# A change to a kernel

A Trainium2 kernel in raw Bass. Each change is traced through the code before it is run; then its result is given, and at the end why.

## The inputs

From the reference program:

~~~python
D_MODEL = 1024
BATCH = 1
SEQ = 512
DEPTH = 1
DEC_BATCH = 8
DEC_SEQ = 16
PAST_LEN = 512
CHUNK = 64
N_MEM = 256
EPS = 1e-6
GDN_HEADS = 4
GDN_DK = 128
GDN_DV = 128
GDN_CONV = 4
GDN_QK = GDN_HEADS * GDN_DK
GDN_V = GDN_HEADS * GDN_DV
GDN_CONV_DIM = 2 * GDN_QK + GDN_V
SC_DIM = 256
SC_GROUPS = 4
SC_CONV = 3
SB_HEADS = 4
SB_DH = 64
SB_W = SB_HEADS * SB_DH
SB_BLOCK = 128
D_MIX = GDN_V + SC_DIM + SB_W
IN_SIZES = (GDN_QK, GDN_QK, GDN_V, GDN_V, GDN_HEADS, GDN_HEADS,
            SC_DIM, SC_DIM, SC_DIM, SB_W, SB_W, SB_W)
D_IN = 2 * GDN_QK + 2 * GDN_V + 2 * GDN_HEADS + 3 * SC_DIM + 3 * SB_W
MEM_HEADS = 4
MEM_DH = 128
MEM_W = MEM_HEADS * MEM_DH
D_FF = 2816
FFN_CONV = 3
kernel_name = "hybrid_streaming_encoder_step"
F32 = jnp.float32
~~~

The reference program's inputs, by name, type and shape:

~~~text
x_prompt: float32 [1, 512, 1024]
x_sample: float32 [8, 16, 1024]
mem_prompt: float32 [1, 256, 1024]
state_gdn: float32 [1, 8, 4, 128, 128]
cache_gdn_conv: float32 [1, 8, 3, 1536]
cache_sc_conv: float32 [1, 8, 2, 256]
cache_sb_k: float32 [1, 8, 512, 4, 64]
cache_sb_v: float32 [1, 8, 512, 4, 64]
cache_mem_k: float32 [1, 8, 256, 4, 128]
cache_mem_v: float32 [1, 8, 256, 4, 128]
cache_ffn_conv: float32 [1, 8, 2, 2816]
norm_mix_g: float32 [1, 1024]
w_in: float32 [1, 1024, 3592]
gdn_conv_w: float32 [1, 4, 1536]
gdn_A_log: float32 [1, 4]
gdn_dt_bias: float32 [1, 4]
gdn_norm_g: float32 [1, 128]
sc_conv_w: float32 [1, 3, 256]
sc_norm_g: float32 [1, 256]
sb_norm_g: float32 [1, 256]
w_mix_out: float32 [1, 1024, 1024]
norm_mem_g: float32 [1, 1024]
mem_in_norm_g: float32 [1, 1024]
w_mq: float32 [1, 1024, 512]
w_mk: float32 [1, 1024, 512]
w_mv: float32 [1, 1024, 512]
mq_norm_g: float32 [1, 128]
mk_norm_g: float32 [1, 128]
w_mo: float32 [1, 512, 1024]
norm_ffn_g: float32 [1, 1024]
w_gate: float32 [1, 1024, 2816]
w_up: float32 [1, 1024, 2816]
ffn_conv_w: float32 [1, 3, 2816]
w_down: float32 [1, 2816, 1024]
~~~

## The kernel

This version passes the check below. Parts that the changes do not touch are left out, as marked.

~~~python
import concourse.bass as bass
from concourse import mybir
from contextlib import ExitStack
import math
F32 = mybir.dt.float32
F32R = mybir.dt.float32r
ALU = mybir.AluOpType
ACT = mybir.ActivationFunctionType
AX = mybir.AxisListType
P = 128
D_MODEL, SEQ, DEC_BATCH, DEC_SEQ, PAST_LEN = 1024, 512, 8, 16, 512
KD = D_MODEL // P
TOK = SEQ + DEC_BATCH * DEC_SEQ
PT = SEQ // P
NT = TOK // P
HALF = TOK // 2
# ... lines 17 to 29 left out
BLK = 2048
# ... lines 31 to 44 left out
ARENA = 16512
R0 = ARENA
R1 = R0 + NT * D_MODEL * 4
R2 = R1 + 2 * KD * TOK * 4
RF = R2 + 5 * BLK * 4
R3 = R2 + 6 * BLK * 4
CQ = R3 + 16 * TOK * 4
# ... lines 52 to 59 left out
R5 = R3 + FT * TOK * 4
MEMV = R5 + NT * 2048 + 2 * TOK * 4 + HEADS * N_MEM * 4
def hybrid_step(nc, A, O):
    ctx = ExitStack()
    with ctx:
        at_r5 = [R5]
        def at(name, shape, offset, dt=F32):
            return nc.alloc_sbuf_tensor_at(name, shape, dt, offset=offset)
# ... lines 68 to 78 left out
        xres = at("xres", [P, NT, D_MODEL], R0)
# ... lines 80 to 82 left out
        scr = [at(f"scr{n}", [P, HEADS, P], R0 + 2048 * n) for n in range(10)]
        att_a = [at(f"att_a{n}", [P, 640], R0 + 5152 * n) for n in range(DEEP)]
        att_m = [at(f"att_m{n}", [P, 648], R0 + 5152 * n + 2560 if n < 3 else MEMV) for n in range(DEEP)]
        att_t = [t[:, 0:640] for t in att_m]
        hhi = at("hhi", [P, KD, TOK], R1, F32R)
        hlo = at("hlo", [P, KD, TOK], R1 + KD * TOK * 4, F32R)
        junk_mk = at("junk_mk", [P, HEADS, P], R3)
        SLOT = (EARLY, EARLY + 4096, EARLY + 8192, MEMV - 4096, RF, RF + 4096,
                R3 + 12 * TOK * 4, R3 + 12 * TOK * 4 + 4096)
        kTs = [at(f"kTs{n}", [P, 2, 512], SLOT[(0, 1, 4, 5)[n % 4]]) for n in range(DEC_BATCH)]
        vraw = [at(f"vraw{n}", [P, 4, 256], SLOT[(2, 3, 6, 7)[n % 4]]) for n in range(DEC_BATCH)]
        qbl = at("qbl", [P, 2, DEC_BATCH, 32], EARLY + 12288)
        ovs = [at(f"ovs{n}", [P, P], EARLY + 14336 + 512 * n) for n in range(2)]
        XT = [at(f"XT{n}", [P, HEADS, P], EARLY + TILE * n) for n in range(NT)]
        qkD = [at(f"qkD{n}", [P, HEADS, P], EARLY + TILE * (NT + n) if n < 2 else RF + TILE * (n - 2)) for n in range(NT)]
        LT = [at(f"LT{n}", [P, HEADS, P], R5 + TILE * n) for n in range(NT)]
        BT = TILE // 2
        XTb = [at(f"XTb{n}", [P, HEADS, BLOCK], R0 + TILE * (1, 1, 3, 3, 5)[n] + BT * (n % 2)) for n in range(NT)]
        Xb = [at(f"Xb{n}", [P, HEADS, BLOCK], R0 + TILE * (7, 7, 9, 9, 5)[n] + BT * (n % 2 if n < PT else 1)) for n in range(NT)]
        lmb = [at(f"lmb{n}", [P, HEADS, BLOCK], CQ + BT * ((n + 8) % LM_RING)) for n in range(LM_RING)]
        stS = at("stS", [P, DEC_BATCH, HEADS, P], R1 + 20480)
        stP = [at(f"stP{n}", [P, HEADS, P], R1 + 20480 + 16384 + 2048 * n) for n in range(2)]
        mkraw = [at(f"mkraw{n}", [P, 2, 512], R1 + 12288 + 4096 * n if n < 7 else EARLY) for n in range(DEC_BATCH)]
        kmT = [at(f"kmT{n}", [P, HEADS, N_MEM], EARLY + 4096 * n if n < 3 else R5 + 3328 + 4096 * (n - 3) if n < 5
                  else R1 + 4096 * (n - 5)) for n in range(DEC_BATCH)]
        vmask = [at(f"vmask{n}", [P, DEC_BATCH, P], R5 + 4096 * n) for n in range(2)]
        apart_q, apart_w = [at("apart_q", [P, 2, HEADS, P], R1), at("apart_w", [P, 2, HEADS, P], R1 + 2 * TILE)]
        smp_vn, smp_o = [at(f"smp{n}", [P, HEADS, P], R1 + TILE * (4 + n)) for n in range(2)]
        rsrc = [[at(f"rsrc{n}{m}", [P, HEADS, P], CQ + TILE * (2 * n + m)) for m in range(2)] for n in range(2)]
        sqG = [at(f"sqG{n}", [P, TOK], CQ + TOK * 4 * n) for n in range(2)]
        rG = [at(f"rG{n}", [P, TOK], KT + TOK * 4 * n) for n in range(2)]
        mxhi = at("mxhi", [P, KD, TOK], R3 + 4 * TOK * 4, F32R)
        mxlo = at("mxlo", [P, KD, TOK], R1, F32R)
        sqA = [at(f"sqA{n}", [P, TOK], EARLY + 2560 * n if n < 4 else RF + 2560 * (n - 4) if n < 7 else SLOT[3]) for n in range(8)]
        sumrow = at("sumrow", [P, TOK], EARLY + 4 * 2560)
        qdiag = [at(f"qdiag{n}", [P, HEADS, P], EARLY + TILE * n) for n in range(2)]
        gT = at("gT", [P, TOK], YB)
        sqM = [at(f"sqM{n}", [P, TOK], R3 + 30720 + 2560 * n) for n in range(HEADS)]
        qrow = at("qrow", [P, TOK], R3 + 30720 + 2560 * HEADS)
        wraw = [at(f"wraw{n}", [P, BLK], R2 + BLK * 4 * n) for n in range(3)]
        wlo = [at(f"wlo{n}", [P, BLK], R2 + BLK * 4 * n, F32R) for n in range(3)]
        whi_gate = at("whi_gate", [P, BLK], EARLY + 4096, F32R)
# ... lines 125 to 130 stand in the diff
        sqx = [at(f"sqx{n}", [P, 2, TOK], EARLY + 5120 * n) for n in range(3)]
        xhi = at("xhi", [P, KD, TOK], R0, F32R)
        xlo = at("xlo", [P, KD, TOK], R3 + KD * TOK * 4, F32R)
        SQX = (0, 1, 2, 1)
        mrow = [at(f"mrow{n}", [P, D_MODEL], CQ + 4096 * n) for n in range(2)]
        rx = at("rx", [P, TOK], YB)
        rcol = at("rcol", [P, NT], YB + TOK * 4)
        qm = at("qm", [P, HEADS, TOK], R3)
        omhi = at("omhi", [P, HEADS, TOK], R3 + 10240, F32R)
        omlo = at("omlo", [P, HEADS, TOK], R3 + 20480, F32R)
        gmem = at("gmem", [P, D_MODEL], R3 + 30720)
        xn2 = [at(f"xn2{n}", [P, D_MODEL], R3 + 34816 + 4096 * n) for n in range(2)]
        junk2 = at("junk2", [P, D_MODEL], R3 + 43008)
        gffn = at("gffn", [P, D_MODEL], R3 + 47104)
        probs = [at(f"probs{n}", [P, HEADS, N_MEM], R3 + 30720 + 4096 * n) for n in range(2)]
        probT = [at(f"probT{n}", [P, HEADS, 2, P], R3 + 38912 + 4096 * n) for n in range(2)]
        qz = [at(f"qz{n}", [P, HEADS, P], (EARLY + 12288, R5 + 11520)[n]) for n in range(2)]
        oms = at("oms", [P, HEADS, P], R3 + 30720)
        mkout = at("mkout", [P, 2, 512], R3 + 51200)
        pz = [at(f"pz{n}", [P, HEADS, 2, P], RF + 2 * TILE * n) for n in range(2)]
        act = at("act", [P, FT, TOK], R3)
        half_block = KD // 2
        S_HI = [EARLY + 5120 * n for n in range(3)] + [R0 + 14848]
        S_LO = [R5 + 3328 + 5120 * n for n in range(3)]
        shi = [at(f"shi{n}", [P, half_block, HALF], o, F32R) for n, o in enumerate(S_HI)]
        u1, u2, u3 = [at(f"u{n + 1}", [P, HALF], R5 + 3328 + 15360 + HALF * 4 * n) for n in range(3)]
        v1, v2, v3 = [at(f"v{n + 1}", [P, HALF], (RF + 3 * TILE, R0 + 12288, R0 + 13568)[n]) for n in range(3)]
        lead_hi, lead_lo = [at(f"lead_{n}", [P, LEAD, TOK], R0 + LEAD * TOK * 4 * i, F32R) for i, n in enumerate(("hi", "lo"))]
        first_hi, first_lo = [at(f"first_{n}", [P, FIRST, TOK], EARLY + FIRST * TOK * 4 * i, F32R) for i, n in enumerate(("hi", "lo"))]
        ckv = keep("ckv", [P, NT, 512])
        yc = keep("yc", [P, 2, TOK])
        scC = at("scC", [P, 2, TOK], at_r5[0] - 2 * TOK * 4)
        w8pad = at("w8pad", [P, KD, 32], MEMV)
        memkT = keep("memkT", [P, HEADS, N_MEM])
        assert at_r5[0] == MEMV
        memv = keep("memv", [P, 2, 512])
        at_cb = at_r5[0]
        cb = [keep(f"cb{n}", [P, 672]) for n in range(2)]
        LTb = [at(f"LTb{n}", [P, HEADS, BLOCK], at_cb + BT * n) for n in range(NT)]
        smp_v, smp_kb, smp_kd = [at(f"smp_{n}", [P, HEADS, P], o) for n, o in
                                 (("v", at_cb), ("kb", at_cb + 2688), ("kd", RF + 3 * TILE))]
        xn3 = [at(f"xn3{n}", [P, D_MODEL], at_r5[0] - 2 * 2688 - 4096 * (2 - n)) for n in range(2)]
# ... lines 173 to 181 left out
        T_AT = {"gate": (R0, R0 + 6144), "up": (RF, at_ones)}
# ... lines 183 to 186 left out
        slo = [at(f"slo{n}", [P, half_block, HALF], o, F32R) for n, o in enumerate(S_LO)]
        sraw = [at(f"sraw{n}", [P, half_block, HALF], o) for n, o in enumerate(S_LO)]
        xq = {(0, 0): at("xq11", [P, half_block, HALF], RF), (0, 1): at("xq12", [P, half_block, HALF], at_ones),
              (1, 0): at("xq21", [P, half_block, HALF], R3 + 51200), (1, 1): at("xq22", [P, half_block, HALF], R3 + 46080)}
        bident = keep("bident", [P, BLOCK])
        newm = keep("newm", [P, 224])
        newi = keep("newi", [P, 224])
        own8 = keep("own8", [P, DEC_BATCH])
        add4 = keep("add4", [P, 8])
        lanes = keep("lanes", [P, LANES])
        epsc = keep("epsc", [P, 1])
        nA = keep("nA", [P, HEADS])
        def lane(name, *dims):
            c, n = LANE_AT[name]
            v = lanes[:, c:c + n]
            return v.rearrange("p (a b) -> p a b", b=dims[-1]) if len(dims) == 2 else v
        w8raw, cacheT, cacheS = lane("w8", KD, 8), lane("cacheT", 12, 24), lane("cacheS", 2, 16)
        gmk, gcw, scw = lane("gmk", DK), lane("gcw", 12, 4), lane("scw", 2, 3)
        gout, gmq, dtb, alog = lane("gout", 8), lane("gmq", 1), lane("dtb", HEADS), lane("alog", HEADS)
        stat = keep("stat", [P, 3, 40])
        gains = keep("gains", [P, 2, KD])
        mstat = keep("mstat", [P, 4, NT, HEADS])
        qscale = keep("qscale", [P, 2, NT, HEADS])
        gba = keep("gba", [P, NT, 8])
        beta = keep("beta", [P, NT, HEADS])
        gdec = keep("gdec", [P, NT, HEADS])
        gtmp = keep("gtmp", [P, 4, NT, HEADS])
        gcs = keep("gcs", [P, NT, 4, HEADS])
        lnr = keep("lnr", [P, NT, HEADS, 2])
        pick = keep("pick", [P, 64])
        ratio = keep("ratio", [P, NT, HEADS])
        gown = keep("gown", [P, HEADS, DEC_BATCH])
        kdec = keep("kdec", [P, NT, HEADS])
        bege = keep("bege", [P, NT, HEADS])
        etot = keep("etot", [P, NT, HEADS])
        etotS = keep("etotS", [P, HEADS, DEC_BATCH])
        cst = keep("cst", [P, 12, 27])
        scst = keep("scst", [P, 2, 18])
        flanes = at("flanes", [P, FT * 19], R5)
        fcw = flanes[:, 0:FT * 3].rearrange("p (a b) -> p a b", b=3)
        cacheF = flanes[:, FT * 3:FT * 19].rearrange("p (a b) -> p a b", b=16)
        fcst = at("fcst", [P, FT, 18], R5 + 1696)
        assert at_r5[0] <= 229344, at_r5[0]
        bank = [ctx.enter_context(nc.psum_tensor(f"bank{b}", [P, 512], F32)) for b in range(8)]
        bank_full = [sem(f"bank_full{b}") for b in range(8)]
        bank_free = [sem(f"bank_free{b}") for b in range(8)]
        w_loaded = [sem(f"w_loaded{n}") for n in range(3)]
# ... lines 234 to 240 stand in the diff
            "yhi_ready", "ylo_ready", "xres_loaded", "gm_loaded", "f_loaded", "qroot_ready", "qscale_ready",
            "max_ready", "prob_ready", "om_hi", "qz_ready", "ffn_conv", "ffn_silu", "ahi_ready",
            "alo_ready", "out_sb", "out_mk", "out_mv", "out_rows", "out_frows", "out_pstate", "out_sstate",
            "quarters", "s_raw", "s_hi", "s_lo", *[f"t{n}_{k}" for n in ("raw", "hi", "lo") for k in ("gate", "up")],
            "rows_kept", "rows_back", "tap_ready", "out_y", "dve_chain", "act_chain", "pool_chain")}
        def flat(t):
            return t[:, :, :].rearrange("p a b -> p (a b)")
        def quad(b):
            return bank[b][:, :].rearrange("p (a b) -> p a b", a=4)
        def conv_s(t):
            return t[:, PAD + SEQ:PAD + SEQ + DEC_BATCH * (PAD + DEC_SEQ)].rearrange("p (b t) -> p b t", b=DEC_BATCH)
        def apart(t, n):
            return t.rearrange("p a (b c t) -> p a b c t", b=DEC_BATCH // 2, c=2)[:, :, :, n, :]
        def act_slots(n):
            if n < LEAD:
                return lead_hi[:, n, :], lead_lo[:, n, :]
            j = (n - LEAD) % (FIRST + KD)
            return (first_hi[:, j, :], first_lo[:, j, :]) if j < FIRST else (hhi[:, j - FIRST, :], hlo[:, j - FIRST, :])
        def last_level(i):
            return LEVELS - 2 if i < PT else SAMPLE_LEVELS - 1
        def half64(g):
            return slice(BLOCK * g, BLOCK * g + BLOCK)
        def packed(b):
            return bank[b][:, 0:HEADS * BLOCK].rearrange("p (a b) -> p a b", a=HEADS)
        def tri(i):
            return uptri if i < PT else up16
        def mixed(f):
            return qkvz[:, f, :] if f < 4 else yb[:, f - 4, :] if f < 6 else yc[:, f - 6, :]
        def at_banks(n):
            return 1 if SB_ITEMS[n][0] == "p" else 2
        turns = [0] * 8
        use = {}
        rings = {"all": tuple(range(8)), "main": (0, 1, 2, 3, 4, 5), "long": (6, 7), "bulk": (0, 1, 2), "woven": (3, 4, 5), "few": (0, 1), "cq": (5, 7, 0, 1), "out": (0, 1, 2, 3, 4), "sums": (5, 6, 7), "tail": (5, 6, 7, 0, 1, 2, 3, 4), "gdn": (2, 3, 4, 5, 6, 7)}
        ring_at = {name: 0 for name in rings}
        ring = ["main"]
        ksteps = [0]
        ends = {}
        def filled(eng, key):
            b, n = use[key]
            eng.wait_ge(bank_full[b], n)
            return b
# ... lines 282 to 290 left out
        def lo_cut(eng, i):
            mine = sum(on_dve(j) == on_dve(i) for j in range(i + 1))
            eng.wait_ge(s["w_lo_dve" if on_dve(i) else "w_lo_ready"], mine)
        def passed(eng, key):
# ... lines 295 to 297 left out
            else:
                eng.wait_ge(s["kstep"], what)
# ... lines 300 to 341 left out
        UNITS = [(name, i, c, h) for name, i in [("sC", B_SC), ("sx", B_SX)] + [(("qkv", n), b) for n, b in enumerate(B_QKV)]
# ... lines 343 to 347 left out
        SQUARE_AT = {u: c for c, u in enumerate((21, 22, 23, 24, 25, 26, 27, 28))}
        SUMS_AT = 29
        FILL = [(("z", n), b, c, h) for n, b in enumerate(B_Z) for c in range(2) for h in range(2)] \
# ... lines 351 to 354 left out
        def _(pe):
# ... lines 356 to 365 left out
            def done(ins, key):
                ins.then_inc(bank_full[use[key][0]], 1)
            def step(ins, key):
                ins.then_inc(s["kstep"], 1)
# ... lines 370 to 389 left out
            def across_half(name, i, h):
                lo_cut(pe, i)
                wh, wl = wv(whi, i), wv(wlo, i)
                hs = slice(h * HALF, (h + 1) * HALF)
                for c in range(2):
                    b = take((name, c, h))
                    for k in range(KD):
                        cs = slice(c * P, (c + 1) * P)
# ... lines 398 to 404 left out
            def unit(name, i, c, h, at="bulk"):
# ... lines 406 to 408 left out
                hs, cs = slice(h * HALF, (h + 1) * HALF), slice(c * P, (c + 1) * P)
# ... lines 410 to 436 left out
                            ins = T.matmul(o, lo[:, t * P:(t + 1) * P], wh[:, kk, :], start=False, stop=(k == nk - 1))
                            if k == nk - 1:
                                done(ins, keys[t])
                        if k < nk - 1:
                            step(ins, (name, half, k))
                        else:
                            ends[(name, half, k)] = ("bank", keys[-1])
                        k += 1
                    ends[i] = ends[(name, half, k - 1)]
                    behind(i)
            def rows_tiles(name, half, blks, left, ts):
                bs = [take((name, half, t)) for t in ts]
                k = 0
                nk = sum(blocks[i][1] for i in blks)
                for i in blks:
                    if ts[0] == 0:
                        lo_cut(pe, i)
                    wh, wl = wv(whi, i), wv(wlo, i)
                    for b, t in zip(bs, ts):
                        tt = slice(t * P, (t + 1) * P)
                        for kk in range(blocks[i][1]):
                            hi, lo = left(half, k + kk)
                            T.matmul(bank[b][:, :], hi[:, tt], wh[:, kk, :], start=(k + kk == 0), stop=False)
                            T.matmul(bank[b][:, :], hi[:, tt], wl[:, kk, :], start=False, stop=False)
                            ins = T.matmul(bank[b][:, :], lo[:, tt], wh[:, kk, :], start=False, stop=(k + kk == nk - 1))
                        if i == blks[-1]:
                            done(ins, (name, half, t))
                    k += blocks[i][1]
                    if ts[-1] == NT - 1:
                        if k < nk:
                            step(ins, i)
                        else:
                            ends[i] = ("bank", (name, half, NT - 1))
            def turn_rows(kind, n, src, ready):
                pe.wait_ge(s["xn_ready"], ready)
                for g in range(2):
                    b = take((kind, n, g))
                    for j in range(4):
                        ins = T.transpose(bank[b][:, j * P:(j + 1) * P], src[:, (4 * g + j) * P:(4 * g + j + 1) * P],
                                          ident[:, :])
                    done(ins, (kind, n, g))
            def scores(n):
# ... lines 479 to 489 stand in the diff
                zo, zn = take(("z", n, 0)), take(("z", n, 1))
                for b2 in range(2):
                    bt = 2 * x + b2
                    pe.wait_ge(s[f"k_cache_loaded{bt}"], 16)
                    for hp in range(2):
                        g = 2 * b2 + hp
                        r = slice(32 * g, 32 * g + 32)
                        last = T.matmul(bank[zo][r, :], qbl[:, hp, bt, :], kTs[bt][:, hp, :], start=True, stop=True)
                        if g == 3:
                            done(last, ("z", n, 0))
                        last = T.matmul(bank[zn][r, 0:P], qbl[:, hp, bt, :], kT[:, hp, SEQ:TOK], start=True, stop=True)
                        if g == 3:
                            done(last, ("z", n, 1))
            def turn_probs(n):
                kind, x, i = SB_ITEMS[n]
                pe.wait_ge(s["A_ready"], n + 1)
                nb = i + 1 if kind == "p" else 5
                lo = 640 - nb * P
                for g in range((nb + 3) // 4):
                    b = take(("AT", n, g))
                    for j in range(4 * g, min(nb, 4 * g + 4)):
                        ins = T.transpose(bank[b][:, (j % 4) * P:(j % 4 + 1) * P],
                                          att_a[n % DEEP][:, lo + j * P:lo + (j + 1) * P], ident[:, :])
                    done(ins, ("AT", n, g))
            oc = {}
            def values_of_pair(n0, n1, hp, i):
                for n in (n0, n1):
                    evacuated(pe, ("AT", n, 0))
                if hp not in oc:
                    oc[hp] = take(("oc", hp), long=True)
                for j in range(i + 1):
                    for h2, n in enumerate((n0, n1)):
                        x = 2 * hp + h2
                        ins = T.matmul(bank[oc[hp]][64 * h2:64 * h2 + 64, i * P:(i + 1) * P],
                                       ckv[:, j, 256 + 64 * x:320 + 64 * x], att_t[n % DEEP][:, j * P:(j + 1) * P],
                                       start=(j == 0), stop=(j == i))
                if n1 in (N_S - 1, NI - 1):
                    done(ins, ("oc", hp))
                    ends[("av", n1)] = ("bank", ("oc", hp))
                else:
                    step(ins, ("av", n1))
                ends[("av", n0)] = ends[("av", n1)]
            def values(n):
# ... lines 533 to 543 left out
                for j in range(5):
                    for g in range(4):
                        b2, hp = divmod(g, 2)
                        v = vraw[2 * x + b2][:, j, hp * P:(hp + 1) * P] if j < 4 \
                            else ckv[:, PT, 256 + hp * P:256 + (hp + 1) * P]
# ... lines 549 to 586 left out
            down("ck", 0, B_CK, lambda h, k: (xhi[:, k, :], xlo[:, k, :]), NT, ready_x, cut=lambda eng, i: None)
            ring[0] = "cq"
            across(("cq", 0), B_CQ, hhi, hlo, ready=lambda c, k: pe.wait_ge(s["hlo_ready"], k + 1) if c == 0 else None)
            ring[0], ring_at["main"] = "main", 2
            pe.wait_ge(s["w8_ready"], 1)
            pe.wait_ge(s["hf_ready"], KD)
            for h in range(2):
                b = take(("gates", h))
                hs = slice(h * HALF, (h + 1) * HALF)
# ... lines 596 to 600 left out
            def turn_gates():
                evacuated(pe, ("gates", 0))
                evacuated(pe, ("gates", 1))
                pe.wait_ge(s["add4_ready"], 1)
# ... lines 605 to 608 left out
            def turn_keys():
                for t in range(NT):
                    evacuated(pe, ("ck", 0, t))
                for hp in range(2):
                    for g, ts in enumerate(((0, 1, 2, 3), (4,))):
                        b = take(("kT", hp, g))
                        for j, t in enumerate(ts):
                            ins = T.transpose(bank[b][:, j * P:(j + 1) * P], ckv[:, t, hp * P:(hp + 1) * P], ident[:, :])
                        done(ins, ("kT", hp, g))
            def square_sums():
                pe.wait_ge(s["consts"], 1)
                bs = [take(("l2", h)) for h in range(2)]
                for part in range(2):
                    pe.wait_ge(s["sq_ready"], 4 * part + 4)
# ... lines 623 to 637 left out
            for u, (name, i, c, h) in enumerate(UNITS):
# ... lines 639 to 648 left out
                if EVENT_AT[u] == 0:
                    for hp in range(2):
                        for g in range(2):
                            evacuated(pe, ("kT", hp, g))
# ... lines 653 to 672 left out
            def key_products(i):
                tt = slice(i * P, (i + 1) * P)
# ... lines 675 to 700 left out
            pe.wait_ge(s["silu_done"], 12)
# ... lines 702 to 707 left out
            def turn_vk(i):
                tt = slice(i * P, (i + 1) * P)
# ... lines 710 to 763 left out
            def by_sample(b, h, left):
                for b2 in range(2):
                    for p in range(DEC_BATCH // 2):
                        r = slice(32 * p, 32 * p + 32)
# ... lines 768 to 804 left out
            for i in range(PT):
                tt = slice(i * P, (i + 1) * P)
# ... lines 807 to 863 left out
            def memory_rows(name, blks, part, bs, behind=lambda kk: None):
                lo_cut(pe, blks[part])
                wh, wl = wv(whi, blks[part]), wv(wlo, blks[part])
                for kk in range(4):
                    k = 4 * part + kk
                    for t in range(2):
                        o, tt = bank[bs[t]][:, :], slice(t * P, (t + 1) * P)
# ... lines 871 to 950 left out
            def sample_scores():
                pe.wait_ge(s["qz_ready"], 3)
                for g in range(2):
                    b = take(("ms", PT, g))
                    for j in range(2):
                        h = 2 * g + j
                        for b2 in range(2):
                            for p in range(DEC_BATCH // 2):
                                bt, r = 2 * p + b2, slice(32 * p, 32 * p + 32)
# ... lines 960 to 964 left out
            def sample_values():
# ... lines 966 to 968 left out
                for h in range(HEADS):
                    for nb in range(2):
                        for b2 in range(2):
                            for p in range(DEC_BATCH // 2):
                                bt, r = 2 * p + b2, slice(32 * p, 32 * p + 32)
# ... lines 974 to 1068 left out
        def _(sp):
# ... lines 1070 to 1091 left out
            for i in range(3, B_OUT[0][0]):
# ... lines 1093 to 1113 left out
                if i == B_QKV[1]:
                    for t in range(NT):
                        evacuated(sp, ("ck", 0, t))
# ... lines 1117 to 1120 left out
            sp.wait_ge(s["conv_done"], 14)
# ... lines 1122 to 1180 left out
                load_w(i)
            sp.wait_ge(s["ffn_conv"], FT)
            D(O["ffn_conv"], fcst[:, :, :]).then_inc(s["out_frows"], 16)
            for i in range(B_DN[0][0] + 2, NB):
                load_w(i)
                if i == B_DN[0][0] + 2:
                    passed(sp, ("dn", 0, LEAD - 1))
                    sp.wait_ge(s["rows_kept"], 16)
                    D(xres[:, :, :], kept).then_inc(s["rows_back"], 16)
            for half in range(2):
                for t in range(NT):
                    evacuated(sp, ("dn", half, t))
                    c = slice(512 * half, 512 * half + 512)
                    dst = O["y_prompt"][t * P:(t + 1) * P, c] if t < PT else O["y_sample"][:, c]
                    D(dst, xres[:, t, c]).then_inc(s["out_y"], 16)
            for name, n in (("out_sb", 4), ("out_mk", 1), ("out_mv", 1), ("out_rows", 2), ("out_frows", 1),
                            ("out_pstate", 1), ("out_sstate", DEC_BATCH), ("out_y", 2 * NT)):
                sp.wait_ge(s[name], 16 * n)
        @block.gpsimd
        def _(pool):
            G = nc.gpsimd
            chain = [0]
            def link(ins):
                chain[0] += 1
                ins.then_inc(s["pool_chain"], 1)
                pool.wait_ge(s["pool_chain"], chain[0])
            sel = G.affine_select
            upper, lower = half64(0), half64(1)
            G.memset(epsc[:, :], EPS).then_inc(s["eps_ready"], 1)
            G.memset(ones[:, :], 1.0).then_inc(s["ones_ready"], 1)
            link(G.memset(ident[:, :], 0.0))
            sel(out=ident[:, :], in_=ident[:, :], compare_op=ALU.not_equal, fill=1.0, base=0, pattern=[[-1, P]],
                channel_multiplier=1).then_inc(s["ident_ready"], 1)
            def cut_lo(i):
                pool.wait_ge(s["w_hi_ready"], i + 1)
                G.tensor_tensor(wv(wlo, i), wv(wraw, i), wv(whi, i).bitcast(F32), ALU.subtract)\
                    .then_inc(s["w_lo_ready"], 1)
            link(G.memset(w8pad[:, :, :], 0.0))
            pool.wait_ge(s["ident_ready"], 1)
            link(G.tensor_tensor(add4[:, :], ident[:, 0:8], ident[:, 32:40], ALU.add))
            link(G.tensor_tensor(add4[:, :], add4[:, :], ident[:, 64:72], ALU.add))
            G.tensor_tensor(add4[:, :], add4[:, :], ident[:, 96:104], ALU.add).then_inc(s["add4_ready"], 1)
# ... lines 1223 to 1228 stand in the diff
            sel(out=uptri[:, :], in_=ones[:, :], compare_op=ALU.is_ge, fill=0.0, base=0, pattern=[[1, P]],
                channel_multiplier=-1)
            sel(out=own8[:, :], in_=own8[:, :], compare_op=ALU.is_ge, fill=0.0, base=0, pattern=[[-DEC_SEQ, DEC_BATCH]],
                channel_multiplier=1)
            grid = [[-DEC_SEQ, DEC_BATCH], [0, DEC_SEQ]]
            s16 = same16[:, :].rearrange("p (a b) -> p a b", a=DEC_BATCH)
            link(sel(out=s16, in_=s16, compare_op=ALU.is_ge, fill=0.0, base=0, pattern=grid, channel_multiplier=1))
            link(sel(out=s16, in_=s16, compare_op=ALU.is_ge, fill=0.0, base=DEC_SEQ - 1,
                     pattern=[[DEC_SEQ, DEC_BATCH], [0, DEC_SEQ]], channel_multiplier=-1))
            s64 = same64[:, :].rearrange("p (a b) -> p a b", a=2)
            link(sel(out=s64, in_=s64, compare_op=ALU.is_ge, fill=0.0, base=0, pattern=[[-64, 2], [0, 64]],
                     channel_multiplier=1))
            link(sel(out=s64, in_=s64, compare_op=ALU.is_ge, fill=0.0, base=63, pattern=[[64, 2], [0, 64]],
                     channel_multiplier=-1))
            sel(out=own8[:, :], in_=own8[:, :], compare_op=ALU.is_ge, fill=0.0, base=DEC_SEQ - 1,
                pattern=[[DEC_SEQ, DEC_BATCH]], channel_multiplier=-1)
            link(G.memset(pick[:, :], 0.0))
            G.memset(pick[:, 32:33], 1.0)
            G.tensor_copy(lmask[:, 0, :], ident[:, :])
            for l in range(1, LEVELS):
                m = 1 << l
                v = lmask[:, l, :].rearrange("p (a b) -> p a b", b=m)
                u = uptri[:, :].rearrange("p (a b) -> p a b", b=m)
                ins = sel(out=v, in_=u, compare_op=ALU.is_ge, fill=0.0, base=0, pattern=[[-m, P // m], [0, m]],
                          channel_multiplier=1)
            link(ins)
            link(G.tensor_copy(up16[:, :], lmask[:, 4, :]))
            for l in range(LEVELS):
                up = lmask[:, l + 1, :] if l < LEVELS - 1 else uptri[:, :]
                link(G.tensor_tensor(lmask[:, l, :], up, lmask[:, l, :], ALU.subtract))
            link(G.tensor_copy(lmask[lower, 0:LEVELS - 1, upper], lmask[lower, 0:LEVELS - 1, lower]))
            link(G.tensor_copy(bident[upper, :], ident[upper, upper]))
            link(G.tensor_copy(bident[lower, :], ident[lower, lower]))
            link(G.tensor_tensor(newi[:, 0:P], same16[:, :], up16[:, :], ALU.subtract))
            for q in range(1, 8):
                link(G.tensor_tensor(newi[:, 0:16], newi[:, 0:16], newi[:, 16 * q:16 * q + 16], ALU.add))
            link(G.tensor_copy(newm[0:64, 96:112], newi[0:64, 0:16]))
            link(G.tensor_copy(newm[64:P, 112:128], newi[64:P, 0:16]))
            G.tensor_scalar(newi[:, :], newm[:, :], -1.0, 1.0, ALU.mult, ALU.add).then_inc(s["consts"], 1)
            past = [n for n in range(NI) if not is_sample(n)]
            for n in past:
                evacuated(pool, ("z", n, 0))
# ... lines 1271 to 1324 left out
            for n, f in enumerate(GN):
# ... lines 1326 to 1355 left out
        def _(act_e):
# ... lines 1357 to 1359 left out
            def link(ins):
                chain[0] += 1
                ins.then_inc(s["act_chain"], 1)
                e.wait_ge(s["act_chain"], chain[0])
            def cut_hi(i):
# ... lines 1365 to 1372 left out
                V(wv(whi, i), wv(wraw, i), ACT.Copy).then_inc(s["w_hi_ready"], 1)
# ... lines 1374 to 1397 left out
            V(whi[0][:, BLK // 2:BLK], wraw[0][:, BLK // 2:BLK], ACT.Copy).then_inc(s["w_hi_ready"], 1)
# ... lines 1399 to 1419 left out
            for t in range(NT):
                b = filled(e, ("ck", 0, t))
# ... lines 1422 to 1427 left out
            rstd(0, 2, sem="mk_rstd")
            def gate(ct):
                e.wait_ge(s["conv_done"], ct + 3)
                V(cb[ct % 2][:, PAD:PAD + TOK], qkvz[:, ct, :], ACT.Sigmoid).then_inc(s["sig_ready"], 1)
            def conv_half(ct, key, h):
                t = cb[ct % 2]
                b = filled(e, key)
                if h == 0:
                    V(t[:, PAD:PAD + HALF], bank[b][:, 0:HALF], ACT.Copy).then_inc(bank_free[b], 1)
                    return
                V(t[:, PAD + HALF:PAD + SEQ], bank[b][:, 0:SEQ - HALF], ACT.Copy)
                V(conv_s(t)[:, :, PAD:], bank[b][:, SEQ - HALF:HALF].rearrange("p (b t) -> p b t", b=DEC_BATCH),
                  ACT.Copy).then_inc(bank_free[b], 1)
            def to_conv(ct, keys):
                conv_half(ct, keys[0], 0)
                conv_half(ct, keys[1], 1)
            def square(c):
                if c == 0:
                    passed(e, ("av", N_S + 3))
                e.wait_ge(s["silu_done"], c + 1)
                V(sqA[c][:, :], qkvz[:, c, :], ACT.Square).then_inc(s["sq_ready"], 1)
            scale = SB_DH ** -0.5
            def sb_in(n):
                kind, x, i = SB_ITEMS[n]
                w = (i + 1) * P if kind == "p" else 640
                if n >= DEEP:
                    filled(e, ("AT", n - DEEP, at_banks(n - DEEP) - 1))
                    if is_sample(n - DEEP):
                        filled(e, ("ov", n - DEEP))
                    else:
                        passed(e, ("av", n - DEEP))
                for g, (c0, c1) in enumerate(((640 - w, 640),) if kind == "p" else ((0, 512), (512, 640))):
                    b = filled(e, ("z", n, g))
                    z = bank[b][:, 0:c1 - c0]
                    V(att_a[n % DEEP][:, c0:c1], z, ACT.Sigmoid, scale=scale)
                    V(att_m[n % DEEP][:, c0:c1], z, ACT.Sigmoid, scale=-scale).then_inc(bank_free[b], 1)
            def sb_turned(n):
                nb = SB_ITEMS[n][2] + 1 if SB_ITEMS[n][0] == "p" else 5
                for g in range(at_banks(n)):
                    b = filled(e, ("AT", n, g))
                    w = min(4, nb - 4 * g) * P
                    V(att_t[n % DEEP][:, 512 * g:512 * g + w], bank[b][:, 0:w], ACT.Copy).then_inc(bank_free[b], 1)
            def to_sbuf_half(dst, key, h):
                b = filled(e, key)
                V(dst[:, h * HALF:(h + 1) * HALF], bank[b][:, 0:HALF], ACT.Copy).then_inc(bank_free[b], 1)
            def to_sbuf(dst, keys):
# ... lines 1474 to 1481 stand in the diff
            def keys_out():
                for hp in range(2):
                    for g, (c0, w) in enumerate(((0, SEQ), (SEQ, P))):
                        b = filled(e, ("kT", hp, g))
                        V(kT[:, hp, c0:c0 + w], bank[b][:, 0:w], ACT.Copy).then_inc(bank_free[b], 1)
            def to_yc(hp):
                b = filled(e, ("oc", hp))
                V(yc[:, hp, 0:SEQ], bank[b][:, :], ACT.Copy).then_inc(bank_free[b], 1)
            def samples_to_yc():
                b = filled(e, ("oc", 2))
                for h2 in range(2):
                    r = slice(64 * h2, 64 * h2 + 64)
                    for hp in range(2):
                        src = bank[b][r, :].rearrange("p (b a q t) -> p b a q t", b=DEC_BATCH, a=2, q=2)[:, :, hp, h2, :]
                        ins = V(yc[r, hp, SEQ:TOK].rearrange("p (b t) -> p b t", b=DEC_BATCH), src, ACT.Copy)
                ins.then_inc(bank_free[b], 1)
            def values_out(n):
                x = SB_ITEMS[n][1]
                if x >= 2:
                    passed(e, ("av", n - 2))
                b = filled(e, ("ov", n))
                V(ovs[x % 2][:, :], bank[b][:, 0:P], ACT.Copy).then_inc(bank_free[b], 1)
            for u, (name, i, c, h) in enumerate(UNITS):
                if c == 0 and h == 0:
                    cut_hi(i + 1)
                key, ct = (name, c, h), (u - 8) // 2
                scored, turned, valued, back = items_at(EVENT_AT[u]) if u in EVENT_AT else (None,) * 4
                if turned is not None:
                    sb_turned(turned)
                if valued is not None and is_sample(valued):
                    values_out(valued)
                if name == "sC":
                    to_sbuf_half(scC[:, c, :], key, h)
                elif name != "sx":
                    if h == 0 and ct < 2:
                        e.wait_ge(s["conv_done"], ct + 1)
                    elif h == 0:
                        e.wait_ge(s["silu_done"], ct - 1)
                    conv_half(ct, key, h)
                if u == 1:
                    keys_out()
                if scored is not None:
                    sb_in(scored)
                if valued == N_S - 1:
                    e.wait_ge(s["conv_done"], 2)
# ... lines 1527 to 1533 left out
                if u == SUMS_AT:
                    to_sbuf(sumrow, [("l2", h) for h in range(2)])
# ... lines 1536 to 1611 left out
            for n in range(2):
                ins = V(apart(apart_q[:, n, :, :], n), apart(qkvz[:, 0:HEADS, SEQ:TOK], n), ACT.Copy)
# ... lines 1614 to 1687 left out
            for t in range(2):
# ... lines 1689 to 1693 left out
                rstd(17 + 4 * t, HEADS, DK, sem="mk_rstd")
# ... lines 1695 to 1707 left out
            to_sbuf(qrow, [("mqn", g) for g in range(2)])
# ... lines 1709 to 1781 left out
            def first_tap(ct):
# ... lines 1783 to 1786 left out
                V(fcst[:, ct, 0:2], t[:, PAD + SEQ - 2:PAD + SEQ], ACT.Copy)
                V(fcst[:, ct, 2:].rearrange("p (b t) -> p b t", b=DEC_BATCH), conv_s(t)[:, :, PAD + DEC_SEQ - 2:], ACT.Copy)
                V(out[:, 0:SEQ], t[:, first:first + SEQ], ACT.Copy, scale=w)
                V(out[:, SEQ:TOK].rearrange("p (b t) -> p b t", b=DEC_BATCH), conv_s(t)[:, :, first:first + DEC_SEQ],
# ... lines 1791 to 1845 left out
        def _(dve):
            V = nc.vector
            chain = [0]
            def link(ins):
                chain[0] += 1
                ins.then_inc(s["dve_chain"], 1)
                dve.wait_ge(s["dve_chain"], chain[0])
            def cut_lo(i):
# ... lines 1854 to 1856 left out
                dve.wait_ge(s["w_hi_ready"], i + 1)
                V.tensor_tensor(wv(wlo, i), wv(wraw, i), wv(whi, i).bitcast(F32), ALU.subtract)\
                    .then_inc(s["w_lo_dve"], 1)
# ... lines 1860 to 1896 left out
            dve.wait_ge(s["w_hi_ready"], 1)
            V.tensor_tensor(wlo[0][:, first:BLK], wraw[0][:, first:BLK], whi[0][:, first:BLK].bitcast(F32), ALU.subtract)\
                .then_inc(s["w_lo_dve"], 1)
# ... lines 1900 to 1919 left out
            for c in range(2):
                for h in range(2):
                    evacuated(dve, (("cq", 0), c, h))
            for t in att_m:
                V.memset(t[:, 640:641], 1.0)
            for h2 in range(2):
                r = slice(64 * h2, 64 * h2 + 64)
                ins = V.tensor_copy(qbl[r, :, :, 16 * h2:16 * h2 + 16],
                                    cq[r, :, SEQ:TOK].rearrange("p a (b t) -> p a b t", b=DEC_BATCH))
# ... lines 1929 to 1932 left out
            def conv(t, out, w, taps, state, npads, taken=None):
                first = PAD + 1 - taps
                ts, os = conv_s(t), out[:, SEQ:TOK].rearrange("p (b t) -> p b t", b=DEC_BATCH)
# ... lines 1936 to 1938 left out
                else:
                    V.tensor_copy(state[:, 0:keep_n], t[:, PAD + SEQ - keep_n:PAD + SEQ])
                    V.tensor_copy(state[:, keep_n:].rearrange("p (b t) -> p b t", b=DEC_BATCH),
                                  ts[:, :, PAD + DEC_SEQ - keep_n:])
                for k in range(1 if taken else 0, taps):
                    a, bb = t[:, first + k:first + k + SEQ], ts[:, :, first + k:first + k + DEC_SEQ]
                    if k == 0:
                        V.tensor_scalar(out[:, 0:SEQ], a, w[:, 0:1], None, ALU.mult)
                        ins = V.tensor_scalar(os, bb, w[:, 0:1], None, ALU.mult)
                    else:
                        V.scalar_tensor_tensor(out=out[:, 0:SEQ], in0=a, scalar=w[:, k:k + 1], in1=out[:, 0:SEQ],
# ... lines 1950 to 1957 left out
            def gdn_conv(ct):
                t = cb[ct % 2]
                if ct >= 2:
                    dve.wait_ge(s["silu_done"], ct - 1)
# ... lines 1962 to 1964 left out
                conv(t, qkvz[:, ct, :], gcw[:, ct, :], 4, cst[:, ct, :], 3).then_inc(s["conv_done"], 1)
            def silu(ct):
                dve.wait_ge(s["sig_ready"], ct + 1)
                V.tensor_tensor(qkvz[:, ct, :], qkvz[:, ct, :], cb[ct % 2][:, PAD:PAD + TOK], ALU.mult)\
                    .then_inc(s["silu_done"], 1)
            def short_conv(c):
# ... lines 1971 to 1979 left out
                V.tensor_tensor(t[:, PAD + HALF:PAD + SEQ], bank[b][:, 0:SEQ - HALF], scC[:, c, HALF:SEQ], ALU.mult)
                V.tensor_tensor(conv_s(t)[:, :, PAD:], bank[b][:, SEQ - HALF:HALF].rearrange("p (b t) -> p b t", b=DEC_BATCH),
                                scC[:, c, SEQ:TOK].rearrange("p (b t) -> p b t", b=DEC_BATCH), ALU.mult)\
# ... lines 1983 to 1985 left out
                conv(t, yb[:, c, :], scw[:, c, :], 3, scst[:, c, :], 2).then_inc(s["conv_done"], 1)
            def gate_yb(c, h):
                b = filled(dve, ("sB", c, h))
                hs = slice(h * HALF, (h + 1) * HALF)
# ... lines 1990 to 2027 left out
            for u, (name, i, c, h) in enumerate(UNITS):
# ... lines 2029 to 2074 left out
            for i in range(NT):
                tt = slice(i * P, (i + 1) * P)
# ... lines 2077 to 2194 left out
            def add_res(name, half, t):
                b = filled(dve, (name, half, t))
                c = slice(512 * half, 512 * half + 512)
# ... lines 2198 to 2205 left out
            def norm_lo(kind, n):
                c = slice(n * P, (n + 1) * P)
# ... lines 2208 to 2234 left out
            for t in range(2):
                dve.wait_ge(s["mk_rstd"], 2 + t)
                c = slice(17 + 4 * t, 21 + 4 * t)
# ... lines 2238 to 2260 left out
            def om_part(i):
                dve.wait_ge(s["om_hi"], i + 1)
                b, _ = use[("om", i)]
                c = slice(i * P, (i + 1) * P)
# ... lines 2265 to 2268 left out
            for n in range(2):
                V.tensor_copy(apart(qz[n][:, :, :], n), apart(qm[:, :, SEQ:TOK], n)).then_inc(s["qz_ready"], 1)
# ... lines 2271 to 2362 left out
            def times(ct, h, other):
                hs = slice(h * HALF, (h + 1) * HALF)
# ... lines 2365 to 2387 left out
            def to_conv(c, h, t, b):
                if h == 0:
                    return plus(cb[c][:, PAD:PAD + HALF], t[:, :], b)
                n = SEQ - HALF
                V.tensor_tensor(cb[c][:, PAD + HALF:PAD + SEQ], t[:, 0:n], bank[b][:, 0:n], ALU.add)
# ... lines 2393 to 2479 left out
def _layout(np, inputs):
# ... lines 2481 to 2485 left out
    x = np.concatenate([i["x_prompt"].reshape(SEQ, D_MODEL), i["x_sample"].reshape(TOK - SEQ, D_MODEL)], axis=0)
# ... lines 2487 to 2523 left out
~~~

## The check

Each version is built for the chip and then run in the instruction-level simulator with its race detector on. The run must end, and the outputs must be finite and agree with the reference within bounds. A version can fail by a data race, a semaphore race, a deadlock, NaN or inf, wrong values, a read of memory that it has not written, or a refusal by the build. The simulator fills memory that was never written with NaN and refuses most reads of bytes that still belong to an earlier tile.

## Change 1, to the kernel above

~~~diff
--- before.py
+++ after.py
@@ -125,6 +125,7 @@
         whi = [at(f"whi{n}", [P, BLK], R2 + BLK * 4 * (3 + n), F32R) for n in range(2)]
         qkvz = at("qkvz", [P, 16, TOK], R3)
         cq = at("cq", [P, 2, TOK], CQ)
+        cq_odd = [at(f"cq_odd{n}", [P, SEQ], o) for n, o in enumerate((R0 + 18016, R3 + 38912))]
         yb = at("yb", [P, 2, TOK], YB)
         kT = at("kT", [P, 2, TOK], KT)
         xT = at("xT", [P, KD, TOK], R3)
@@ -234,7 +235,7 @@
         s = {n: sem(n) for n in (
             "eps_ready", "ident_ready", "consts", "small_loaded", "gains_loaded", "w_first", "w_first_lo", *[f"x_loaded{n}" for n in range(X_PARTS)], "ones_ready", "xhi_ready", "xlo_ready", "sqx_ready", "sqs_ready", "rx_ready",
             "hf_ready", "hhi_ready", "hlo_ready", "mrow_loaded", "memT_loaded", "mem_hi", "mem_lo", "mk_rstd", "pz_ready", "rstd_ready", "xn_ready", "h_hi_ready",
-            "w_hi_ready", "w_lo_ready", "w_lo_dve", "w8_ready", "add4_ready", "kstep", "conv_done", "sig_ready", "silu_done", "sq_ready",
+            "w_hi_ready", "w_lo_ready", "w_lo_dve", "w8_ready", "add4_ready", "kstep", "conv_done", "cq_zeros", "sig_ready", "silu_done", "sq_ready",
             "l2_ready", "ratio_act", "ratio_ready", "decay_row", "decay_src", "beta_src", "gates", "gates_act", "dif_ready", "dt_ready", "dtu_ready", "small_exp",
             "lt_ready", "xt0_ready", "xb_ready", "xt_zero", "lb_ready", "lm_ready", "kd_ready", *[f"v_cache_loaded{n}" for n in range(DEC_BATCH)],
             *[f"k_cache_loaded{n}" for n in range(DEC_BATCH)], "yb_ready", "apart_zero", "apart_ready", "A_ready", "q_blocks", "past_ready", "st_loaded", "vm_ready", "sqf_ready", "rf_ready", "y_ready",
@@ -479,11 +480,10 @@
                 kind, x, i = SB_ITEMS[n]
                 if kind == "p":
                     hp, h2 = divmod(x, 2)
-                    r = slice(64 * h2, 64 * h2 + 64)
                     b = take(("z", n, 0))
                     w = (i + 1) * P
-                    done(T.matmul(bank[b][:, 0:w], cq[r, hp, i * P:(i + 1) * P], kT[r, hp, 0:w], start=True, stop=True),
-                         ("z", n, 0))
+                    q = cq_odd[hp][:, i * P:(i + 1) * P] if h2 else cq[:, hp, i * P:(i + 1) * P]
+                    done(T.matmul(bank[b][:, 0:w], q, kT[:, hp, 0:w], start=True, stop=True), ("z", n, 0))
                     return
                 if x == 0:
                     pe.wait_ge(s["q_blocks"], 1)
@@ -1223,6 +1223,14 @@
             pool.wait_ge(s["small_loaded"], 16)
             G.tensor_copy(w8pad[:, :, 0:8], w8raw[:, :, :]).then_inc(s["w8_ready"], 1)
             pool.wait_ge(s["hhi_ready"], KD)
+            for t in range(NT):
+                filled(pool, ("ck", 0, t))
+            pool.wait_ge(s["w8_ready"], 1)
+            link(G.memset(cq[64:P, :, 0:SEQ], 0.0))
+            for n in range(2):
+                ins = G.memset(cq_odd[n][0:64, :], 0.0)
+            ins.then_inc(s["cq_zeros"], 1)
+            pool.wait_ge(s["cq_zeros"], 1)
             for t, v in ((newm, 0.0), (own8, 1.0), (same16, 1.0)):
                 G.memset(t[:, :], v)
             link(G.memset(same64[:, :], 1.0))
@@ -1474,8 +1482,16 @@
                 for h in range(2):
                     to_sbuf_half(dst, keys[h], h)
             cut_hi(B_SC)
+            e.wait_ge(s["cq_zeros"], 1)
             for c in range(2):
-                to_sbuf(cq[:, c, :], [(("cq", 0), c, h) for h in range(2)])
+                for h in range(2):
+                    b = filled(e, (("cq", 0), c, h))
+                    V(cq[0:64, c, h * HALF:(h + 1) * HALF], bank[b][0:64, 0:HALF], ACT.Copy)
+                    n = HALF if h == 0 else SEQ - HALF
+                    ins = V(cq_odd[c][64:P, h * HALF:h * HALF + n], bank[b][64:P, 0:n], ACT.Copy)
+                    if h == 1:
+                        ins = V(cq[64:P, c, SEQ:TOK], bank[b][64:P, n:HALF], ACT.Copy)
+                    ins.then_inc(bank_free[b], 1)
             def z_out(f):
                 n, c, h = f // 4, f // 2 % 2, f % 2
                 to_sbuf_half(qkvz[:, 12 + 2 * n + c, :], (("z", n), c, h), h)
~~~

### Trace

1. The diff, in order.
- New views `cq_odd[0]` at R0+18016 and `cq_odd[1]` at R3+38912, each [128, 512] fp32, 2048 bytes.
- New semaphore `cq_zeros`.
- `scores`: prompt items contract all 128 partitions, with `cq[:, hp]` for even heads and `cq_odd[hp]` for odd heads, against the whole of `kT[:, hp]`.
- Pool: waits for the five `ck` fills and for `w8_ready`, zeroes `cq[64:P, :, 0:SEQ]` and `cq_odd[n][0:64]`, increments `cq_zeros` once and waits on it.
- Scalar queue: waits on `cq_zeros`, then evacuates each cq bank in two or three copies, with one `bank_free` increment.

2. Arithmetic of the new product. For h2 = 0 the stationary operand holds q of the even head in rows 0-63 and zeros in rows 64-127, so the odd head's rows of `kT` contribute zero. For h2 = 1, `cq_odd` has zeros in rows 0-63 and q in rows 64-127. `kT` columns 0 to 511 are written over all 128 partitions by `keys_out`, so no unwritten value meets a zero. Trips: i = 0 takes q columns 0-127 and w = 128; i = 2 takes 256-383 and w = 384; i = 3 takes 384-511 and w = 512, one full bank. The result is the same score.

3. Are all bytes of cq written? HALF = 320. At h = 0, `cq[0:64, c, 0:320]` and `cq_odd[c][64:P, 0:320]` are written. At h = 1, n = 512 - 320 = 192: `cq[0:64, c, 320:640]`, `cq_odd[c][64:P, 320:512]`, and `cq[64:P, c, 512:640]` from bank columns 192:320, which is 128 columns on both sides. The memset covers rows 64-127, columns 0-511. The `qbl` copy on the vector queue reads `cq[r, :, SEQ:TOK]` for both row halves; both are written. No hole remains for c = 0 or c = 1.

4. Does one `bank_free` increment cover several copies? The increment sits on the last copy of each group. The Trainium skill's PSUM page states that ScalarE's queue is strict FIFO, and `conv_half` at h = 1 is arranged the same way. Four groups give four increments, as the four old `to_sbuf_half` calls did, so later counts on the banks are unchanged.

5. Do the zeros reach the tensor engine in order? Pool increments `cq_zeros` on the second `cq_odd` memset. The cq memset is linked, hence finished earlier. The first `cq_odd` memset touches partitions 0-63, the same Pool cores as the second, and each core takes its share in issue order. The scalar queue waits `cq_zeros` >= 1, then copies and frees the banks. `qbl` is built after `evacuated(dve, (("cq", 0), c, h))`; the tensor engine's own wait before `scores` had to cover the old cq copies and those still end in the same increments.

6. Is a cycle introduced? Pool now waits for the `ck` fills. No printed Pool output between the waits and `consts` feeds the `down("ck", ...)` call. The scalar queue evacuates `ck` before its new wait. `consts` comes later than before, but its printed tensor-engine wait is in `square_sums`, called after `cq`. The chain is ck fill, zeros, cq copies; it does not close on itself.

7. Storage of `cq_odd[0]`: R0+18016 to R0+20064. With four slots, `att_a[3]` starts at R0+15456 and ends at R0+18016, exactly below. `xhi` fills R0 to R0+20480 and is read by `ck`; the five fills end those reads before Pool writes. The scalar writes to rows 64-127 also follow `cq_zeros`. `scr[8]`, `scr[9]` and some `Xb` views share the range in the later recurrence. The Pool lines for it begin with `evacuated(pool, ("z", n, 0))` over all prompt items, which implies the scores were consumed. The other writers are left out.

8. Storage of `cq_odd[1]`: R3+38912 to R3+40960. `xlo` spans R3+20480 to R3+40960, its reads ending with the same `ck` fills. The last SLOT is R3+30720+4096, 4096 bytes long, so it ends at R3+38912. `qkvz` row 15 (R3+38400 to R3+40960) is also there: `z_out` writes it for f = 6 and 7. Could that come while scores still read? The first 512 bytes of row 15 already share SLOT 7 with the sample values, so these writes wait for at least part of the attention. Each waits for a filled z bank, and the tensor engine completes matmuls in program order. The position of FILL against the last prompt item is left out.

9. Storage of `cq` itself, now written earlier, by Pool. `mrow[0]` is CQ to CQ+4096 and `mrow[1]` follows; the memset covers CQ to CQ+2048 and CQ+2560 to CQ+4608 in rows 64-127. Are the reads of `mrow` finished? In the old order the first cq write came on the scalar queue after `rstd(0, 2, sem="mk_rstd")`. Pool does not wait on `mk_rstd`; it is ordered after `hhi_ready` at KD and the `ck` fills. The lines that read `mrow` are left out, so whether they precede those events cannot be settled. This is the one place where an ordering was dropped and not visibly replaced.

10. Legality: partition starts are 0 and 64, with 64 partitions each; Pool touches SBUF only; the ScalarE copies keep their partitions and read fp32 PSUM.

11. Weighing. Values, counts and wait chains close, and both new buffers abut their neighbours exactly behind a wait that frees `xhi` and `xlo`. The riskiest access is Pool's memset of `cq` over `mrow`; if it is unordered the result is a data race. `pool.wait_ge(s["hhi_ready"], KD)` and the `ck` waits are the lines that can close it, and no printed line contradicts them. The forecast is a pass, with that race as the chief alternative.

Verdict before the run: it passes the check (chance of passing: 60 in 100).

### Result

The version failed with a data race.

~~~text
RaceCondition: Single-core race (core 0)
WRITE(cq_190) without proper synchronization with prior op WRITE(mrow0_201) that updates mrow_loaded to 16, but this WRITE only waited on mrow_loaded >= 0. The prior op is SDMA packets on HWDGE queue of SP (qSPDynamicHW) engines 0,1,2,3,4,5,6,7,8,9,10,11,12,13,14,15 (#10 on engine 0).
Prior Instruction I-7073 :  SP DMACopy out=[dt.float32@mrow0_201_set:[[1024, 128], [1, 1024]]] in=[dt.float32@in_mem_prompt_set:[[1024, 128], [1, 1024]]] queue=qSPDynamicHW mode=Copy oob_is_err=True cce_op=AluOpType.bypass single_packet=False ant_dge_precooked=True  update:S[mrow_loaded]+=16
Current Instruction I-7352 :  PL Memset wait:S[w8_ready]>=1 out=[dt.float32@cq_190_set+81920:[[1280, 64], [640, 2], [1, 512]]] mode=Const constant=0  update:S[pool_chain]++1
~~~

## Trying a fix

Step 9 found it. WRITE(cq_190) is Pool's memset I-7352, whose own wait is w8_ready >= 1; the prior WRITE(mrow0_201) is SP's load I-7073, raising mrow_loaded to 16. A wait on the first mk_rstd restores the place of the old cq write, likely after the reads of both mrow tiles too.

~~~diff
--- before.py
+++ after.py
@@ -1227,4 +1227,5 @@
                 filled(pool, ("ck", 0, t))
             pool.wait_ge(s["w8_ready"], 1)
+            pool.wait_ge(s["mk_rstd"], 1)
             link(G.memset(cq[64:P, :, 0:SEQ], 0.0))
             for n in range(2):
~~~

The vector queue's later waits for 2 + t suggest that the first rstd gives one mk_rstd increment. It stands before the scalar queue's cq_zeros wait, so no cycle is visible, and later increments follow it. Likely it comes after the mrow loads and reads. A hidden mrow reader elsewhere, or z_out writing row 15 over cq_odd[1] while scores still read it, remains the main risk; a pass is somewhat likelier. Chance of passing: 66 in 100.

The patched version passed the check.

The run confirms that waiting for the first `mk_rstd` closes the reported pair, with no other race or cycle in the simulator (not run on a chip). The patch cures the fault and keeps the change. That the `rstd` follows the reads of both `mrow` tiles rests on left-out lines. The wait also holds back the `cq_odd` zeros and the masks after them, which are not part of the reported pair.

## Why change 1 failed

Before the change, the first printed `cq` writes followed `rstd(0, 2, sem="mk_rstd")` by ScalarE's queue order, and Pool does not inherit that order. The Trainium skill's DMA page gives the deciding rule: only the full semaphore count says that data has landed, and completion is not FIFO per issuing engine. A late load could therefore overwrite the zeros on a chip, so harm is possible (not run).

The trace in hindsight. Step 11 went wrong: "`pool.wait_ge(s["hhi_ready"], KD)` and the `ck` waits are the lines that can close it, and no printed line contradicts them." Step 9 had named the overlap and the lost order, then left them undecided. It also asked only about reads of `mrow`, not about the DMA that writes it.

The printed code pointed to the race. The `ck` product is given `xhi` and `xlo`, and `hhi` belongs to the same token path, while `mrow` has a semaphore of its own. Nothing printed makes the completion of that path imply that the memory rows have landed. The printed `rstd` line stood between the `ck` copies and the old `cq` writes, whereas Pool took only the `ck` fills. The patched version passed with that one missing order added.

The recounted offsets in steps 3, 7, 8 and 9 hold.

To carry over. When the first write to a reused buffer moves to another engine, list every earlier tenant of its bytes, the DMA that fills it included, and find a wait on the new engine that implies each one; an order held only by the old engine's queue does not move along.
